# A change to a kernel

A Trainium2 kernel in Tile for eight cores. Each change is traced through the code before it is run; then its result is given, and at the end why.

## The inputs

From the reference program:

~~~python
D_MODEL = 1024
BATCH = 1
SEQ = 512
DEPTH = 1
DEC_BATCH = 1
DEC_SEQ = 256
PAST_LEN = 128
DA_HEADS = 4
DA_HEAD_DIM = 64
DA_V_DIM = 2 * DA_HEAD_DIM
DA_WIDTH = DA_HEADS * DA_V_DIM
Q_BLOCK = 128
T5_BUCKETS = 32
T5_MAX_DIST = 128
GRID_W = 64
NA_HEADS = 8
NA_HEAD_DIM = 64
NA_WIDTH = NA_HEADS * NA_HEAD_DIM
NA_ROWS_MAX = 8
NA_COLS = 16
SPLIT_SIZES = (
    DA_HEADS * 2 * DA_HEAD_DIM,
    DA_HEADS * 2 * DA_HEAD_DIM,
    DA_WIDTH,
    DA_WIDTH,
    NA_WIDTH,
    NA_WIDTH,
    NA_WIDTH,
    NA_WIDTH,
    2 * D_MODEL,
)
IN_WIDTH = 4 * DA_WIDTH + 4 * NA_WIDTH + 2 * D_MODEL
NORM_EPS = 1e-6
SUBLN_EPS = 1e-5
kernel_name = "gated_diffattn_natten_encoder"
_drawn_inputs = setup_float32
def setup_float32(seed: int = 0) -> dict:
    key = jax.random.key(0)
    ks = jax.random.split(key, 15)
    def nrm(k, shape, scale):
        return jax.random.normal(k, shape, jnp.float32) * scale
    return {
        "x_prompt": nrm(ks[0], (BATCH, SEQ, D_MODEL), 1.0),
        "x_sample": nrm(ks[1], (DEC_BATCH, DEC_SEQ, D_MODEL), 1.0),
        "t5_rel_bias": nrm(ks[2], (T5_BUCKETS, DA_HEADS), 0.5),
        "pre_norm_w": 1.0 + nrm(ks[3], (DEPTH, D_MODEL), 0.05),
        "post_norm_w": 1.0 + nrm(ks[4], (DEPTH, D_MODEL), 0.05),
        "w_in": nrm(ks[5], (DEPTH, D_MODEL, IN_WIDTH), D_MODEL ** -0.5),
        "lambda_q1": nrm(ks[6], (DEPTH, DA_HEAD_DIM), 0.1),
        "lambda_k1": nrm(ks[7], (DEPTH, DA_HEAD_DIM), 0.1),
        "lambda_q2": nrm(ks[8], (DEPTH, DA_HEAD_DIM), 0.1),
        "lambda_k2": nrm(ks[9], (DEPTH, DA_HEAD_DIM), 0.1),
        "subln_w": 1.0 + nrm(ks[10], (DEPTH, DA_V_DIM), 0.05),
        "na_rpb": nrm(ks[11], (DEPTH, NA_HEADS, 2 * NA_ROWS_MAX - 1, 2 * NA_COLS - 1), 0.5),
        "w_o_diff": nrm(ks[12], (DEPTH, DA_WIDTH, D_MODEL), DA_WIDTH ** -0.5),
        "w_o_na": nrm(ks[13], (DEPTH, NA_WIDTH, D_MODEL), NA_WIDTH ** -0.5),
        "w_out": nrm(ks[14], (DEPTH, D_MODEL, D_MODEL), D_MODEL ** -0.5),
    }
def setup_float32(seed=0):
    import zlib
    import numpy as np
    out = dict(_drawn_inputs(seed))
    spreads = {}
    factors = {'lambda_q1': 3.009, 'lambda_k2': 8.0}
    for name, (base, spread) in spreads.items():
        noise = np.random.default_rng([zlib.crc32(name.encode()), seed]).standard_normal(out[name].shape)
        drawn = base * np.exp(spread * noise) if base else spread * noise
        out[name] = jnp.asarray(drawn.astype(out[name].dtype))
    for name, factor in factors.items():
        out[name] = (out[name] * factor).astype(out[name].dtype)
    return out
def setup_inputs():
    return {k: jnp.asarray(v).astype(jnp.bfloat16) for k, v in setup_float32(0).items()}
~~~

## The kernel

This version passes the check below.

~~~python
import numpy as np
import ml_dtypes
import concourse.bass as bass
from concourse import mybir
F32 = mybir.dt.float32
BF16 = mybir.dt.bfloat16
ALU = mybir.AluOpType
ACTF = mybir.ActivationFunctionType
GROUPS = [list(range(8))]
NEG = -1.0e30
NORM_EPS = 1e-6
SUBLN_EPS = 1e-5
LAM_INIT = 0.2
def input_shard_spec():
    return {}
def _bucket_onehot():
    rel = np.arange(1024) - 511
    nb, max_exact = 16, 8
    ret = np.where(rel > 0, nb, 0)
    n = np.abs(rel)
    nf = np.maximum(n, 1).astype(np.float32)
    large = max_exact + (
        np.log(nf / np.float32(max_exact)) / np.float32(np.log(128 / max_exact)) * np.float32(nb - max_exact)
    ).astype(np.int32)
    large = np.minimum(large, nb - 1)
    bucket = ret + np.where(n < max_exact, n, large)
    return (bucket[None, :] == np.arange(32)[:, None]).astype(ml_dtypes.bfloat16)
def _col_mask():
    cq = ((127 - np.arange(128)) % 64)[:, None]
    ck = np.arange(64)[None, :]
    start = np.clip(cq - 8, 0, 48)
    return np.where((ck >= start) & (ck < start + 16), 0.0, NEG).astype(np.float32)
def _constants():
    eye = np.eye(128, dtype=np.float32)
    return np.concatenate([eye, eye[::-1], _col_mask()], axis=1).astype(ml_dtypes.bfloat16)
def _selectors():
    rows = []
    for c in range(8):
        da = 1.0 if c < 4 else 0.0
        na = 1.0 - da
        rows.append([da, na, da / 128.0, da * SUBLN_EPS + na, 0.5 * (1.0 - LAM_INIT) * da, 0.5 * na, -LAM_INIT * da + na, 0.0])
    return np.array(rows, np.float32)
def kernel(tc, ins, outs):
    nc = tc.nc
    V, S, P, T, Y = nc.vector, nc.scalar, nc.gpsimd, nc.tensor, nc.sync
    xs = [ins["x_prompt"], ins["x_sample"]]
    w_in = ins["w_in"]
    onehot_d = nc.inline_tensor(_bucket_onehot(), name="bucket_onehot")
    const_d = nc.inline_tensor(_constants(), name="const_table")
    sel_d = nc.inline_tensor(_selectors(), name="core_sel")
    flat_d = nc.dram_tensor("flat_bias", [16, 1024], BF16)
    ET = mybir.EngineType
    with (
        tc.sbuf_pool(name="const", bufs=1) as cp,
        tc.sbuf_pool(name="work", bufs=3) as wp,
        tc.psum_pool(name="ps", bufs=1) as pp,
        tc.manual_schedule(engines={ET.PE, ET.SP, ET.Activation, ET.DVE, ET.Pool}),
    ):
        nbuf = {"s": 3, "p": 2, "f": 2, "m": 1}
        def psum(tag, name, shape=(128, 512), dtype=F32):
            return pp.tile(list(shape), dtype, tag=tag, name=name, bufs=nbuf[tag])
        xt = [cp.tile([128, 1024], BF16, name=f"x{t}") for t in range(6)]
        wt = [cp.tile([128, 8, 128], BF16, name=f"wt{b}") for b in range(4)]
        wg = cp.tile([128, 8, 256], BF16, name="wg")
        def load_x(t):
            src = xs[0][0, t * 128:(t + 1) * 128, :] if t < 4 else xs[1][0, (t - 4) * 128:(t - 3) * 128, :]
            Y.dma_start(out=xt[t][:], in_=src)
        def load_w(b):
            Y.dma_start(out=wt[b][:], in_=w_in[0, :, bass.ds(base + b * 512, 128)].rearrange("(k p) c -> p k c", p=128))
        ctab = cp.tile([128, 320], BF16, name="ctab")
        S.dma_start(out=ctab[:], in_=const_d[:, :])
        ident, aident, mask = ctab[:, 0:128], ctab[:, 128:256], ctab[:, 256:320]
        wrow = cp.tile([9, 128], BF16, name="wrow")
        S.dma_start(out=wrow[0:8, :], in_=ins["pre_norm_w"][0, :].rearrange("(k p) -> k p", p=128))
        S.dma_start(out=wrow[8:9, :], in_=ins["subln_w"][0:1, :])
        t5 = cp.tile([32, 4], BF16, name="t5")
        S.dma_start(out=t5[:], in_=ins["t5_rel_bias"][:, :])
        onehot = cp.tile([32, 1024], BF16, name="onehot")
        S.dma_start(out=onehot[:], in_=onehot_d[:, :])
        for t in range(4):
            load_x(t)
        pid = Y.partition_id()
        base = (pid // 4) * 2048 + (pid % 4) * 128
        load_w(1)
        load_w(0)
        load_x(4)
        load_x(5)
        warm = cp.tile([128, 512], BF16, name="warm")
        V.memset(warm[:], 0.0)
        rp = cp.tile([8, 1024], BF16, name="rp")
        V.memset(rp[:], 0.0)
        onecol = cp.tile([128, 1], BF16, name="onecol")
        V.memset(onecol[:], 1.0)
        mhalf = cp.tile([128, 8], F32, name="mhalf")
        V.memset(mhalf[:], -0.5)
        gpid = P.partition_id()
        sel = cp.tile([128, 8], F32, name="sel")
        P.dma_start(out=sel[:], in_=sel_d[bass.ds(gpid, 1), :].to_broadcast([128, 8]))
        P.dma_start(
            out=rp[:, 48:48 + 960].rearrange("h (r c) -> h r c", c=64)[:, :, 0:31],
            in_=ins["na_rpb"][0, :, :, :],
        )
        QZ = [cp.tile([128, 768], BF16, name=f"QZ{m}") for m in range(2)]
        P.memset(QZ[0][64:128, :], 0.0)
        P.memset(QZ[1][0:64, :], 0.0)
        lam_in = cp.tile([128, 4, 64], BF16, name="lam_in")
        def load_lambda():
            for i, k in enumerate(["lambda_q1", "lambda_k1", "lambda_q2", "lambda_k2"]):
                P.dma_start(out=lam_in[:, i, :], in_=ins[k][0:1, :].to_broadcast([128, 64]))
        wps = psum("m", "warm_ps")
        def warmup(n):
            for i in range(n):
                T.matmul(wps[:], warm[:, 0:128], warm[:], start=True, stop=True)
        warmup(5)
        identf = cp.tile([128, 128], F32, name="identf")
        V.tensor_copy(identf[:], ident)
        t5d = cp.tile([32, 8], BF16, name="t5d")
        V.tensor_copy(t5d[:].rearrange("b (h m) -> b h m", m=2), t5[:].unsqueeze(2).to_broadcast([32, 4, 2]))
        wcol_ps = psum("f", "wcol_ps", (128, 1024), BF16)
        T.transpose(wcol_ps[:, 0:9], wrow[:, :], ident[0:9, 0:9])
        wcol = cp.tile([128, 9], F32, name="wcol")
        V.tensor_copy(wcol[:], wcol_ps[:, 0:9])
        flat = cp.tile([8, 1024], BF16, name="flat")
        fps = []
        for i in range(2):
            fp = psum("f", "fp")
            T.matmul(fp[0:8, :], t5d[:], onehot[:, i * 512:(i + 1) * 512], start=True, stop=True)
            fps.append(fp)
        S.activation(flat[:, 0:512], fps[0][0:8, :], ACTF.Copy)
        S.activation(flat[:, 512:1024], fps[1][0:8, :], ACTF.Copy)
        Y.dma_start(out=flat_d[0:8, :], in_=flat[:])
        Y.dma_start(out=flat_d[8:16, :], in_=rp[:])
        load_w(2)
        load_w(3)
        E = [cp.tile([128, 896], BF16, name=f"E{m}") for m in range(2)]
        for m in range(2):
            row = flat_d[bass.ds(pid * 2 + m, 1), :]
            Y.dma_start(out=E[m][:], in_=bass.AP(row.tensor, row.offset, [[1, 128], [1, 896]]))
        Y.dma_start(out=wg[:], in_=w_in[0, :, bass.ds(pid * 256 + 4096, 256)].rearrange("(k p) c -> p k c", p=128))
        isDA, isNA, msA, msB = sel[:, 0:1], sel[:, 1:2], sel[:, 2:3], sel[:, 3:4]
        hT = cp.tile([128, 8, 768], BF16, name="hT")
        ss = cp.tile([128, 6], F32, name="ss")
        rstd = cp.tile([128, 6], F32, name="rstd")
        junkA = cp.tile([128, 1024], BF16, name="junkA")
        junkV = cp.tile([128, 1024], BF16, name="junkV")
        Rb = cp.tile([128, 768], F32, name="Rb")
        tps = {}
        def xpose(t):
            g, i = t // 2, t % 2
            if i == 0:
                tps[g] = [psum("sp"[h], "tp", (128, 4, 256), BF16) for h in range(2)]
            for kt in range(8):
                T.transpose(tps[g][kt // 4][:, kt % 4, i * 128:(i + 1) * 128], xt[t][:, kt * 128:(kt + 1) * 128], ident)
        def xevac_v(g):
            V.tensor_tensor(
                hT[:, 0:4, g * 256:(g + 1) * 256], tps[g][0][:], wcol[:, 0:4].unsqueeze(2).to_broadcast([128, 4, 256]), ALU.mult
            )
        def xevac_s(g):
            for k in range(4):
                S.activation(hT[:, 4 + k, g * 256:(g + 1) * 256], tps[g][1][:, k, :], ACTF.Copy, scale=wcol[:, 4 + k:5 + k])
        def stat_s(t):
            S.activation(junkA[:], xt[t][:], ACTF.Square, accum_out=ss[:, t:t + 1])
        def stat_v(t):
            V.tensor_tensor_reduce(junkV[:], xt[t][:], xt[t][:], 1.0, 0.0, ALU.mult, ALU.add, ss[:, t:t + 1])
        def rpow(g):
            sl = slice(2 * g, 2 * g + 2)
            P.tensor_scalar(rstd[:, sl], ss[:, sl], 1.0 / 1024, NORM_EPS, ALU.mult, ALU.add)
            P.tensor_tensor(rstd[:, sl], rstd[:, sl], mhalf[:, 0:2], ALU.pow)
        def bcast_rstd(g):
            rb = psum("f", "rb", (128, 256))
            for i in range(2):
                T.transpose(rb[:, i * 128:(i + 1) * 128], rstd[:, 2 * g + i:2 * g + i + 1].to_broadcast([128, 128]), identf[:])
            V.tensor_copy(Rb[:, g * 256:(g + 1) * 256], rb[:])
        KT = cp.tile([128, 768], BF16, name="KT")
        Vm = [[cp.tile([128, 2, 128], BF16, name=f"V{m}_{p}") for p in range(3)] for m in range(2)]
        zs = cp.tile([128, 768], BF16, name="zs")
        sg = cp.tile([128, 8, 2, 96], BF16, name="sg")
        def proj(lhs, lo, n):
            ps = psum("f", "proj")
            for kt in range(8):
                T.matmul(ps[:, 0:n], lhs(kt), hT[:, kt, lo:lo + n], start=kt == 0, stop=kt == 7)
            return ps
        def qproj(lo, n):
            ps = proj(lambda kt: wt[0][:, kt, :], lo, n)
            for m in range(2):
                r = slice(64 * m, 64 * m + 64)
                V.scalar_tensor_tensor(
                    QZ[m][r, lo:lo + n].rearrange("p (t q) -> p t q", q=128)[:, :, ::-1],
                    ps[r, 0:n].rearrange("p (t q) -> p t q", q=128), 0.125,
                    Rb[r, lo:lo + n].rearrange("p (t q) -> p t q", q=128), ALU.mult, ALU.mult)
        def kproj(lo, n):
            ps = proj(lambda kt: wt[1][:, kt, :], lo, n)
            V.tensor_tensor(KT[:, lo:lo + n], ps[:, 0:n], Rb[:, lo:lo + n], ALU.mult)
        def vproj(p):
            ps = psum("f", "vps", (128, 2, 128))
            for i in range(2):
                t = 2 * p + i
                for kt in range(8):
                    T.matmul(ps[:, i, :], hT[:, kt, t * 128:(t + 1) * 128], wt[2][:, kt, :], start=kt == 0, stop=kt == 7)
            v0, v1 = Vm[0][p], Vm[1][p]
            V.tensor_tensor(v0[:], ps[:], rstd[:, 2 * p:2 * p + 2].unsqueeze(2).to_broadcast([128, 2, 128]), ALU.mult)
            P.tensor_scalar(v1[:, :, 0:64], v0[:, :, 0:64], isDA, None, ALU.mult)
            P.tensor_copy(v1[:, :, 64:128], v0[:, :, 64:128])
            P.tensor_scalar(v0[:, :, 64:128], v0[:, :, 64:128], isDA, None, ALU.mult)
        def zproj(lo, n):
            ps = proj(lambda kt: wt[3][:, kt, :], lo, n)
            zf = wp.tile([128, 512], F32, name="zf", bufs=2)
            zt = wp.tile([128, 512], F32, name="zt", bufs=2)
            V.tensor_tensor(zf[:, 0:n], ps[:, 0:n], Rb[:, lo:lo + n], ALU.mult)
            S.activation(zt[:, 0:n], zf[:, 0:n], ACTF.Tanh, scale=0.5)
            V.scalar_tensor_tensor(zs[:, lo:lo + n], zt[:, 0:n], 1.0, zf[:, 0:n], ALU.add, ALU.mult)
        def gproj(i, lo, n):
            ns = n // 64 if lo < 512 else 8
            ps = proj(lambda kt: wg[:, kt, i * 128:(i + 1) * 128], lo, n)
            gf = wp.tile([128, 512], F32, name="gf", bufs=2)
            V.tensor_tensor(gf[:, 0:n], ps[:, 0:n], Rb[:, lo:lo + n], ALU.mult)
            gt = wp.tile([128, 512], F32, name="gt", bufs=2)
            S.activation(gt[:, 0:n], gf[:, 0:n], ACTF.Tanh, scale=0.5)
            dst = sg[:, lo // 64:lo // 64 + ns, i, 0:64] if lo < 512 else sg[:, :, i, 64:96]
            P.tensor_scalar(dst, gt[:, 0:n].rearrange("p (s q) -> p s q", s=ns), 0.5, 0.5, ALU.mult, ALU.add)
        ozT = cp.tile([128, 8, 96], BF16, name="ozT")
        units = [(t, m) for t in range(6) for m in range(2)]
        state = {}
        PTs = {}
        def pe_s(u):
            t, m = units[u]
            k0, nk = (0, 512) if t < 4 else (512, 256)
            sp = psum("s", "sp")
            T.matmul(sp[:, 0:nk], QZ[m][:, t * 128:(t + 1) * 128], KT[:, k0:k0 + nk], start=True, stop=True)
            state[u] = sp
        def dve_max(u):
            t, m = units[u]
            nk = 512 if t < 4 else 256
            e0 = 384 - 128 * (t if t < 4 else t - 4)
            sp = state[u]
            nm = wp.tile([128, 1], F32, name="nm", bufs=4)
            V.tensor_tensor_reduce(sp[:, 0:nk], sp[:, 0:nk], E[m][:, e0:e0 + nk], -1.0, 3.0e38, ALU.add, ALU.min, nm[:])
            state[u] = (sp, nm)
        def act_exp(u):
            t, m = units[u]
            nk = 512 if t < 4 else 256
            sp, nm = state[u]
            pr = wp.tile([128, 512], BF16, name="pr", bufs=4)
            sm = wp.tile([128, 1], F32, name="sm", bufs=4)
            S.activation(pr[:, 0:nk], sp[:, 0:nk], ACTF.Exp, bias=nm[:], scale=-1.0, accum_out=sm[:])
            state[u] = (pr, sm)
        def dve_diag(u):
            t, m = units[u]
            pr, sm = state[u]
            rc = wp.tile([128, 1], F32, name="rc", bufs=4)
            V.reciprocal(rc[:], sm[:])
            dg = wp.tile([128, 128], BF16, name="dg", bufs=4)
            if m == 0:
                V.tensor_scalar(dg[:], aident, rc[:], None, ALU.mult)
            else:
                V.tensor_scalar(dg[:], aident, rc[:], s1[:], ALU.mult, ALU.mult)
            state[u] = (pr, dg)
        def pe_t(u):
            t, m = units[u]
            g, i = t // 2, t % 2
            pr, dg = state[u]
            if g not in PTs:
                PTs[g] = wp.tile([128, 2, 4, 256], BF16, name="PT", bufs=2)
            nkt = 4 if t < 4 else 2
            pt = psum("p", "pt", (128, 4, 128))
            for kt in range(nkt):
                T.matmul(pt[:, kt, :], pr[:, kt * 128:(kt + 1) * 128], dg[:], start=True, stop=True)
            state[u] = (pt, nkt, PTs[g][:, m, 0:nkt, i * 128:(i + 1) * 128])
        def ev_pt(u, eng):
            pt, nkt, dst = state.pop(u)
            if eng is S:
                S.activation(dst, pt[:, 0:nkt, :], ACTF.Copy)
            else:
                V.tensor_copy(dst, pt[:, 0:nkt, :])
        gstate = {}
        def pv(g):
            PT = PTs[g]
            nkt = 4 if g < 2 else 2
            kb = 0 if g < 2 else 4
            mt = psum("m", "op")
            op = mt[:, 0:256]
            for m in range(2):
                for kt in range(nkt):
                    T.matmul(op, Vm[m][(kb + kt) // 2][:, (kb + kt) % 2, :], PT[:, m, kt, :], start=m == 0 and kt == 0, stop=m == 1 and kt == nkt - 1)
            sq = wp.tile([128, 256], BF16, name="sq", bufs=2)
            S.activation(sq[:], op, ACTF.Square)
            u = wp.tile([128, 256], F32, name="u", bufs=2)
            V.scalar_tensor_tensor(u[:], op, wh[:], zs[:, g * 256:(g + 1) * 256], ALU.mult, ALU.mult)
            gstate[g] = (mt, sq, u)
        def post1(g):
            mt, sq, u = gstate[g]
            for i in range(2):
                T.matmul(mt[:, 256 + i:257 + i], sq[:, i * 128:(i + 1) * 128], onecol[:], start=True, stop=True)
            ms = wp.tile([128, 2], F32, name="ms", bufs=2)
            V.tensor_scalar(ms[:], mt[:, 256:258], msA, msB, ALU.mult, ALU.add)
            rs = wp.tile([128, 2], F32, name="rs", bufs=2)
            P.tensor_tensor(rs[:], ms[:], mhalf[:, 0:2], ALU.pow)
            gstate[g] = (mt, rs, u)
        def post2(g):
            mt, rs, u = gstate.pop(g)
            for i in range(2):
                T.transpose(mt[:, 256 + i * 128:384 + i * 128], rs[:, i:i + 1].to_broadcast([128, 128]), identf[:])
            if g < 2:
                dst, n = ozT[:, 4 * g:4 * g + 4, 0:64], 4
            else:
                dst, n = ozT[:, :, 64:96], 8
            V.tensor_tensor(dst, u[:].rearrange("p (s q) -> p s q", s=n), mt[:, 256:512].rearrange("p (s q) -> p s q", s=n), ALU.mult)
        stat_s(0)
        xpose(0)
        stat_v(1)
        xpose(1)
        rpow(0)
        xevac_v(0)
        xevac_s(0)
        stat_s(2)
        xpose(2)
        stat_v(3)
        xpose(3)
        rpow(1)
        bcast_rstd(0)
        xevac_v(1)
        xevac_s(1)
        bcast_rstd(1)
        load_lambda()
        lsum = cp.tile([128, 2], F32, name="lsum")
        ljunk = cp.tile([128, 64], F32, name="ljunk")
        lexp = cp.tile([128, 2], F32, name="lexp")
        nl = cp.tile([128, 1], F32, name="nl")
        s1 = cp.tile([128, 1], F32, name="s1")
        wh = cp.tile([128, 1], F32, name="wh")
        maskI = cp.tile([128, 64], BF16, name="maskI")
        V.tensor_scalar(wh[:], wcol[:, 8:9], sel[:, 4:5], sel[:, 5:6], ALU.mult, ALU.add)
        V.tensor_scalar(maskI[:], mask, isNA, None, ALU.mult)
        kproj(0, 512)
        qproj(0, 256)
        for m in range(2):
            Ev = E[m][:].rearrange("p (j c) -> p j c", c=64)
            V.tensor_tensor(Ev, Ev, maskI[:].unsqueeze(1).to_broadcast([128, 14, 64]), ALU.add)
        for u in range(3):
            pe_s(u)
        stat_s(4)
        dve_max(0)
        act_exp(0)
        qproj(256, 256)
        for i in range(2):
            V.tensor_tensor_reduce(
                ljunk[:], lam_in[:, 2 * i, :], lam_in[:, 2 * i + 1, :], 1.0, 0.0, ALU.mult, ALU.add, lsum[:, i:i + 1]
            )
        S.activation(lexp[:], lsum[:], ACTF.Exp)
        dve_max(1)
        act_exp(1)
        xpose(4)
        xpose(5)
        V.tensor_tensor(nl[:], lexp[:, 1:2], lexp[:, 0:1], ALU.subtract)
        V.tensor_scalar(s1[:], nl[:], isDA, sel[:, 6:7], ALU.mult, ALU.add)
        dve_diag(0)
        xevac_v(2)
        xevac_s(2)
        stat_v(5)
        rpow(2)
        fill = {
            0: [lambda: vproj(0)],
            1: [lambda: bcast_rstd(2), lambda: vproj(1)],
            2: [lambda: zproj(0, 256)],
            3: [lambda: qproj(512, 256)],
            4: [lambda: kproj(512, 256)],
            5: [lambda: zproj(256, 256)],
            6: [lambda: vproj(2)],
            7: [lambda: zproj(512, 256)],
            9: [lambda: gproj(0, 512, 256)],
            10: [lambda: gproj(1, 512, 256)],
        }
        for u in range(12):
            if u + 1 < 12:
                dve_diag(u + 1)
            pe_t(u)
            if u + 3 < 12:
                pe_s(u + 3)
            ev_pt(u, S)
            if u + 2 < 12:
                dve_max(u + 2)
                act_exp(u + 2)
            for f in fill.get(u, []):
                f()
            if u in (4, 8, 11):
                pv((u - 3) // 4)
            if u in (5, 9):
                post1((u - 5) // 4)
            if u in (6, 10):
                post2((u - 6) // 4)
        gproj(0, 0, 256)
        post1(2)
        gproj(0, 256, 256)
        post2(2)
        wo = [cp.tile([128, 4, 1024], BF16, name=f"wo{i}") for i in range(2)]
        Y.dma_start(out=wo[0][:], in_=ins["w_o_diff"][0].rearrange("(k p) c -> p k c", p=128))
        Y.dma_start(out=wo[1][:], in_=ins["w_o_na"][0].rearrange("(k p) c -> p k c", p=128))
        wout = [cp.tile([128, 4, 1024], BF16, name=f"wout{i}") for i in range(2)]
        Y.dma_start(out=wout[0][:], in_=ins["w_out"][0, 0:512, :].rearrange("(k p) c -> p k c", p=128))
        Y.dma_start(out=wout[1][:], in_=ins["w_out"][0, 512:1024, :].rearrange("(k p) c -> p k c", p=128))
        postw = cp.tile([96, 1024], BF16, name="postw")
        Y.dma_start(out=postw[:], in_=ins["post_norm_w"][0:1, :].to_broadcast([96, 1024]))
        xo = cp.tile([96, 1024], BF16, name="xo")
        Y.dma_start(out=xo[0:64, :], in_=xs[0][0, bass.ds(pid * 64, 64), :])
        Y.dma_start(out=xo[64:96, :], in_=xs[1][0, bass.ds(pid * 32, 32), :])
        ozr = cp.tile([128, 8, 96], BF16, name="ozr")
        sgr = cp.tile([128, 8, 2, 96], BF16, name="sgr")
        with tc.collective(replica_groups=GROUPS, shared_outs=[ozr[:], sgr[:]], sems=2) as cc:
            inc2 = cc.remote_dma_broadcast_einops(ozr[:], ozT[:], remote_sem=cc.sems[0], rearrange="R p S f -> S p R f")
            gproj(1, 0, 512)
            inc = cc.remote_dma_broadcast_einops(
                sgr[:].rearrange("p r i f -> p r (i f)"), sg[:].rearrange("p s i f -> p s (i f)"),
                remote_sem=cc.sems[1], rearrange="R p S f -> S p R f")
            cc.wait_inc(cc.sems[0], inc2, acquire=[ozr[:]])
            cc.wait_inc(cc.sems[1], inc, acquire=[sgr[:]])
        mT = [cp.tile([128, 4, 96], BF16, name=f"mT{i}") for i in range(2)]
        for jb in range(2):
            t1 = wp.tile([128, 4, 96], BF16, name="t1", bufs=2)
            t2 = wp.tile([128, 4, 96], BF16, name="t2", bufs=2)
            for b, tt in ((0, t1), (1, t2)):
                yp = psum("pf"[b], "yp", (128, 4, 96))
                for jj in range(4):
                    j = jb * 4 + jj
                    for kt in range(4):
                        T.matmul(yp[:, jj, :], wo[b][:, kt, j * 128:(j + 1) * 128], ozr[:, b * 4 + kt, :], start=kt == 0, stop=kt == 3)
                gsel = sgr[:, 4 * b + 2 * jb:4 * b + 2 * jb + 2, :, :].rearrange("p r i f -> p (r i) f")
                V.tensor_tensor(tt[:], yp[:], gsel, ALU.mult)
            V.tensor_tensor(mT[jb][:], t1[:], t2[:], ALU.add)
        os_ = [psum("s", "ot") for _ in range(2)]
        ssq = cp.tile([96, 2], F32, name="ssq")
        ojunk = cp.tile([96, 1024], F32, name="ojunk")
        for kt in range(8):
            for h in range(2):
                T.matmul(os_[h][0:96, :], mT[kt // 4][:, kt % 4, :], wout[kt // 4][:, kt % 4, h * 512:(h + 1) * 512], start=kt == 0, stop=kt == 7)
        for h in range(2):
            S.activation(ojunk[:, h * 512:(h + 1) * 512], os_[h][0:96, :], ACTF.Square, accum_out=ssq[:, h:h + 1])
        sst = cp.tile([96, 1], F32, name="sst")
        V.tensor_tensor(sst[:], ssq[:, 0:1], ssq[:, 1:2], ALU.add)
        V.tensor_scalar(sst[:], sst[:], 1.0 / 1024, NORM_EPS, ALU.mult, ALU.add)
        ro = cp.tile([96, 1], F32, name="ro")
        P.tensor_tensor(ro[:], sst[:], mhalf[0:96, 0:1], ALU.pow)
        y = cp.tile([96, 1024], BF16, name="y")
        yt = cp.tile([96, 1024], BF16, name="yt")
        for h in range(2):
            c = slice(h * 512, h * 512 + 512)
            V.scalar_tensor_tensor(yt[:, c], os_[h][0:96, :], ro[:], postw[:, c], ALU.mult, ALU.mult)
            V.tensor_tensor(y[:, c], yt[:, c], xo[:, c], ALU.add)
        every = cp.tile([96, 8, 1024], BF16, name="every")
        with tc.collective(replica_groups=GROUPS, shared_outs=[every[:]], sems=1) as cc:
            inc = cc.remote_dma_broadcast_einops(every[:], y[:], remote_sem=cc.sems[0], repeat="R p f -> S p R f")
            cc.wait_inc(cc.sems[0], inc, acquire=[every[:]])
        Y.dma_start(out=outs[0][0].rearrange("(c p) f -> p c f", p=64), in_=every[0:64, :, :])
        S.dma_start(out=outs[1][0].rearrange("(c p) f -> p c f", p=32), in_=every[64:96, :, :])
~~~

## The check

Each version is built for the chip and then run in the instruction-level simulator with its race detector on. The run must end, and the outputs must be finite and agree with the reference within bounds. A version can fail by a data race, a semaphore race, a deadlock, NaN or inf, wrong values, a read of memory that it has not written, or a refusal by the build. The simulator fills memory that was never written with NaN and refuses most reads of bytes that still belong to an earlier tile. Tile gives a tile its slot at its first write; tiles of one tag take their slots in the order in which the code first writes them, while other ready work may be reordered; a deadlock over slots is found when the kernel is built.

## Change 1, to the kernel above

~~~diff
--- before.py
+++ after.py
@@ -68,75 +68,77 @@
         def load_w(b):
             Y.dma_start(out=wt[b][:], in_=w_in[0, :, bass.ds(base + b * 512, 128)].rearrange("(k p) c -> p k c", p=128))
         ctab = cp.tile([128, 320], BF16, name="ctab")
+        t5 = cp.tile([32, 4], BF16, name="t5")
+        onehot = cp.tile([32, 1024], BF16, name="onehot")
+        wrow = cp.tile([9, 128], BF16, name="wrow")
+        lam_in = cp.tile([128, 4, 64], BF16, name="lam_in")
+        rp = cp.tile([8, 1024], BF16, name="rp")
+        sel = cp.tile([128, 8], F32, name="sel")
         S.dma_start(out=ctab[:], in_=const_d[:, :])
         ident, aident, mask = ctab[:, 0:128], ctab[:, 128:256], ctab[:, 256:320]
-        wrow = cp.tile([9, 128], BF16, name="wrow")
-        S.dma_start(out=wrow[0:8, :], in_=ins["pre_norm_w"][0, :].rearrange("(k p) -> k p", p=128))
-        S.dma_start(out=wrow[8:9, :], in_=ins["subln_w"][0:1, :])
-        t5 = cp.tile([32, 4], BF16, name="t5")
         S.dma_start(out=t5[:], in_=ins["t5_rel_bias"][:, :])
-        onehot = cp.tile([32, 1024], BF16, name="onehot")
         S.dma_start(out=onehot[:], in_=onehot_d[:, :])
         for t in range(4):
             load_x(t)
         pid = Y.partition_id()
         base = (pid // 4) * 2048 + (pid % 4) * 128
         load_w(1)
-        load_w(0)
-        load_x(4)
-        load_x(5)
         warm = cp.tile([128, 512], BF16, name="warm")
         V.memset(warm[:], 0.0)
-        rp = cp.tile([8, 1024], BF16, name="rp")
         V.memset(rp[:], 0.0)
         onecol = cp.tile([128, 1], BF16, name="onecol")
         V.memset(onecol[:], 1.0)
         mhalf = cp.tile([128, 8], F32, name="mhalf")
         V.memset(mhalf[:], -0.5)
-        gpid = P.partition_id()
-        sel = cp.tile([128, 8], F32, name="sel")
-        P.dma_start(out=sel[:], in_=sel_d[bass.ds(gpid, 1), :].to_broadcast([128, 8]))
+        P.dma_start(out=wrow[0:8, :], in_=ins["pre_norm_w"][0, :].rearrange("(k p) -> k p", p=128))
         P.dma_start(
             out=rp[:, 48:48 + 960].rearrange("h (r c) -> h r c", c=64)[:, :, 0:31],
             in_=ins["na_rpb"][0, :, :, :],
         )
+        P.dma_start(out=wrow[8:9, :], in_=ins["subln_w"][0:1, :])
+        gpid = P.partition_id()
+        P.dma_start(out=sel[:], in_=sel_d[bass.ds(gpid, 1), :].to_broadcast([128, 8]))
+        for i, k in enumerate(["lambda_q1", "lambda_k1", "lambda_q2", "lambda_k2"]):
+            P.dma_start(out=lam_in[:, i, :], in_=ins[k][0:1, :].to_broadcast([128, 64]))
         QZ = [cp.tile([128, 768], BF16, name=f"QZ{m}") for m in range(2)]
-        P.memset(QZ[0][64:128, :], 0.0)
-        P.memset(QZ[1][0:64, :], 0.0)
-        lam_in = cp.tile([128, 4, 64], BF16, name="lam_in")
-        def load_lambda():
-            for i, k in enumerate(["lambda_q1", "lambda_k1", "lambda_q2", "lambda_k2"]):
-                P.dma_start(out=lam_in[:, i, :], in_=ins[k][0:1, :].to_broadcast([128, 64]))
         wps = psum("m", "warm_ps")
         def warmup(n):
             for i in range(n):
                 T.matmul(wps[:], warm[:, 0:128], warm[:], start=True, stop=True)
-        warmup(5)
+        warmup(8)
+        V.memset(QZ[0][64:128, :], 0.0)
+        V.memset(QZ[1][0:64, :], 0.0)
         identf = cp.tile([128, 128], F32, name="identf")
         V.tensor_copy(identf[:], ident)
         t5d = cp.tile([32, 8], BF16, name="t5d")
-        V.tensor_copy(t5d[:].rearrange("b (h m) -> b h m", m=2), t5[:].unsqueeze(2).to_broadcast([32, 4, 2]))
-        wcol_ps = psum("f", "wcol_ps", (128, 1024), BF16)
-        T.transpose(wcol_ps[:, 0:9], wrow[:, :], ident[0:9, 0:9])
         wcol = cp.tile([128, 9], F32, name="wcol")
-        V.tensor_copy(wcol[:], wcol_ps[:, 0:9])
         flat = cp.tile([8, 1024], BF16, name="flat")
-        fps = []
-        for i in range(2):
-            fp = psum("f", "fp")
-            T.matmul(fp[0:8, :], t5d[:], onehot[:, i * 512:(i + 1) * 512], start=True, stop=True)
-            fps.append(fp)
-        S.activation(flat[:, 0:512], fps[0][0:8, :], ACTF.Copy)
-        S.activation(flat[:, 512:1024], fps[1][0:8, :], ACTF.Copy)
-        Y.dma_start(out=flat_d[0:8, :], in_=flat[:])
-        Y.dma_start(out=flat_d[8:16, :], in_=rp[:])
-        load_w(2)
-        load_w(3)
         E = [cp.tile([128, 896], BF16, name=f"E{m}") for m in range(2)]
-        for m in range(2):
-            row = flat_d[bass.ds(pid * 2 + m, 1), :]
-            Y.dma_start(out=E[m][:], in_=bass.AP(row.tensor, row.offset, [[1, 128], [1, 896]]))
-        Y.dma_start(out=wg[:], in_=w_in[0, :, bass.ds(pid * 256 + 4096, 256)].rearrange("(k p) c -> p k c", p=128))
+        def make_wcol():
+            wcol_ps = psum("f", "wcol_ps", (128, 1024), BF16)
+            T.transpose(wcol_ps[:, 0:9], wrow[:, :], ident[0:9, 0:9])
+            V.tensor_copy(wcol[:], wcol_ps[:, 0:9])
+        def bias_rows():
+            V.tensor_copy(t5d[:].rearrange("b (h m) -> b h m", m=2), t5[:].unsqueeze(2).to_broadcast([32, 4, 2]))
+            for i in range(2):
+                fp = psum("f", "fp")
+                T.matmul(fp[0:8, :], t5d[:], onehot[:, i * 512:(i + 1) * 512], start=True, stop=True)
+                if i == 0:
+                    V.tensor_copy(flat[:, 0:512], fp[0:8, :])
+                else:
+                    S.activation(flat[:, 512:1024], fp[0:8, :], ACTF.Copy)
+            Y.dma_start(out=flat_d[0:8, :], in_=flat[:])
+            Y.dma_start(out=flat_d[8:16, :], in_=rp[:])
+        def rest_of_loads():
+            load_w(0)
+            load_x(4)
+            load_x(5)
+            for m in range(2):
+                row = flat_d[bass.ds(pid * 2 + m, 1), :]
+                Y.dma_start(out=E[m][:], in_=bass.AP(row.tensor, row.offset, [[1, 128], [1, 896]]))
+            load_w(2)
+            load_w(3)
+            Y.dma_start(out=wg[:], in_=w_in[0, :, bass.ds(pid * 256 + 4096, 256)].rearrange("(k p) c -> p k c", p=128))
         isDA, isNA, msA, msB = sel[:, 0:1], sel[:, 1:2], sel[:, 2:3], sel[:, 3:4]
         hT = cp.tile([128, 8, 768], BF16, name="hT")
         ss = cp.tile([128, 6], F32, name="ss")
@@ -182,15 +184,17 @@
             return ps
         def qproj(lo, n):
             ps = proj(lambda kt: wt[0][:, kt, :], lo, n)
-            for m in range(2):
-                r = slice(64 * m, 64 * m + 64)
-                V.scalar_tensor_tensor(
-                    QZ[m][r, lo:lo + n].rearrange("p (t q) -> p t q", q=128)[:, :, ::-1],
-                    ps[r, 0:n].rearrange("p (t q) -> p t q", q=128), 0.125,
-                    Rb[r, lo:lo + n].rearrange("p (t q) -> p t q", q=128), ALU.mult, ALU.mult)
+            def ev():
+                for m in range(2):
+                    r = slice(64 * m, 64 * m + 64)
+                    V.scalar_tensor_tensor(
+                        QZ[m][r, lo:lo + n].rearrange("p (t q) -> p t q", q=128)[:, :, ::-1],
+                        ps[r, 0:n].rearrange("p (t q) -> p t q", q=128), 0.125,
+                        Rb[r, lo:lo + n].rearrange("p (t q) -> p t q", q=128), ALU.mult, ALU.mult)
+            return [ev]
         def kproj(lo, n):
             ps = proj(lambda kt: wt[1][:, kt, :], lo, n)
-            V.tensor_tensor(KT[:, lo:lo + n], ps[:, 0:n], Rb[:, lo:lo + n], ALU.mult)
+            return [lambda: V.tensor_tensor(KT[:, lo:lo + n], ps[:, 0:n], Rb[:, lo:lo + n], ALU.mult)]
         def vproj(p):
             ps = psum("f", "vps", (128, 2, 128))
             for i in range(2):
@@ -198,26 +202,34 @@
                 for kt in range(8):
                     T.matmul(ps[:, i, :], hT[:, kt, t * 128:(t + 1) * 128], wt[2][:, kt, :], start=kt == 0, stop=kt == 7)
             v0, v1 = Vm[0][p], Vm[1][p]
-            V.tensor_tensor(v0[:], ps[:], rstd[:, 2 * p:2 * p + 2].unsqueeze(2).to_broadcast([128, 2, 128]), ALU.mult)
-            P.tensor_scalar(v1[:, :, 0:64], v0[:, :, 0:64], isDA, None, ALU.mult)
-            P.tensor_copy(v1[:, :, 64:128], v0[:, :, 64:128])
-            P.tensor_scalar(v0[:, :, 64:128], v0[:, :, 64:128], isDA, None, ALU.mult)
+            def ev():
+                V.tensor_tensor(v0[:], ps[:], rstd[:, 2 * p:2 * p + 2].unsqueeze(2).to_broadcast([128, 2, 128]), ALU.mult)
+                P.tensor_scalar(v1[:, :, 0:64], v0[:, :, 0:64], isDA, None, ALU.mult)
+                P.tensor_copy(v1[:, :, 64:128], v0[:, :, 64:128])
+                P.tensor_scalar(v0[:, :, 64:128], v0[:, :, 64:128], isDA, None, ALU.mult)
+            return [ev]
         def zproj(lo, n):
             ps = proj(lambda kt: wt[3][:, kt, :], lo, n)
             zf = wp.tile([128, 512], F32, name="zf", bufs=2)
             zt = wp.tile([128, 512], F32, name="zt", bufs=2)
-            V.tensor_tensor(zf[:, 0:n], ps[:, 0:n], Rb[:, lo:lo + n], ALU.mult)
-            S.activation(zt[:, 0:n], zf[:, 0:n], ACTF.Tanh, scale=0.5)
-            V.scalar_tensor_tensor(zs[:, lo:lo + n], zt[:, 0:n], 1.0, zf[:, 0:n], ALU.add, ALU.mult)
+            def ev():
+                V.tensor_tensor(zf[:, 0:n], ps[:, 0:n], Rb[:, lo:lo + n], ALU.mult)
+                S.activation(zt[:, 0:n], zf[:, 0:n], ACTF.Tanh, scale=0.5)
+            return [ev, lambda: V.scalar_tensor_tensor(zs[:, lo:lo + n], zt[:, 0:n], 1.0, zf[:, 0:n], ALU.add, ALU.mult)]
         def gproj(i, lo, n):
             ns = n // 64 if lo < 512 else 8
             ps = proj(lambda kt: wg[:, kt, i * 128:(i + 1) * 128], lo, n)
             gf = wp.tile([128, 512], F32, name="gf", bufs=2)
-            V.tensor_tensor(gf[:, 0:n], ps[:, 0:n], Rb[:, lo:lo + n], ALU.mult)
             gt = wp.tile([128, 512], F32, name="gt", bufs=2)
-            S.activation(gt[:, 0:n], gf[:, 0:n], ACTF.Tanh, scale=0.5)
             dst = sg[:, lo // 64:lo // 64 + ns, i, 0:64] if lo < 512 else sg[:, :, i, 64:96]
-            P.tensor_scalar(dst, gt[:, 0:n].rearrange("p (s q) -> p s q", s=ns), 0.5, 0.5, ALU.mult, ALU.add)
+            def ev():
+                V.tensor_tensor(gf[:, 0:n], ps[:, 0:n], Rb[:, lo:lo + n], ALU.mult)
+                S.activation(gt[:, 0:n], gf[:, 0:n], ACTF.Tanh, scale=0.5)
+                P.tensor_scalar(dst, gt[:, 0:n].rearrange("p (s q) -> p s q", s=ns), 0.5, 0.5, ALU.mult, ALU.add)
+            return [ev]
+        def now(stages):
+            for f in stages:
+                f()
         ozT = cp.tile([128, 8, 96], BF16, name="ozT")
         units = [(t, m) for t in range(6) for m in range(2)]
         state = {}
@@ -233,23 +245,26 @@
             nk = 512 if t < 4 else 256
             e0 = 384 - 128 * (t if t < 4 else t - 4)
             sp = state[u]
-            nm = wp.tile([128, 1], F32, name="nm", bufs=4)
+            nm = wp.tile([128, 1], F32, name="nm", bufs=5)
             V.tensor_tensor_reduce(sp[:, 0:nk], sp[:, 0:nk], E[m][:, e0:e0 + nk], -1.0, 3.0e38, ALU.add, ALU.min, nm[:])
             state[u] = (sp, nm)
         def act_exp(u):
             t, m = units[u]
             nk = 512 if t < 4 else 256
             sp, nm = state[u]
-            pr = wp.tile([128, 512], BF16, name="pr", bufs=4)
-            sm = wp.tile([128, 1], F32, name="sm", bufs=4)
+            pr = wp.tile([128, 512], BF16, name="pr", bufs=5)
+            sm = wp.tile([128, 1], F32, name="sm", bufs=5)
             S.activation(pr[:, 0:nk], sp[:, 0:nk], ACTF.Exp, bias=nm[:], scale=-1.0, accum_out=sm[:])
             state[u] = (pr, sm)
+        def dve_recip(u):
+            pr, sm = state[u]
+            rc = wp.tile([128, 1], F32, name="rc", bufs=5)
+            V.reciprocal(rc[:], sm[:])
+            state[u] = (pr, rc)
         def dve_diag(u):
             t, m = units[u]
-            pr, sm = state[u]
-            rc = wp.tile([128, 1], F32, name="rc", bufs=4)
-            V.reciprocal(rc[:], sm[:])
-            dg = wp.tile([128, 128], BF16, name="dg", bufs=4)
+            pr, rc = state[u]
+            dg = wp.tile([128, 128], BF16, name="dg", bufs=5)
             if m == 0:
                 V.tensor_scalar(dg[:], aident, rc[:], None, ALU.mult)
             else:
@@ -284,15 +299,15 @@
                     T.matmul(op, Vm[m][(kb + kt) // 2][:, (kb + kt) % 2, :], PT[:, m, kt, :], start=m == 0 and kt == 0, stop=m == 1 and kt == nkt - 1)
             sq = wp.tile([128, 256], BF16, name="sq", bufs=2)
             S.activation(sq[:], op, ACTF.Square)
-            u = wp.tile([128, 256], F32, name="u", bufs=2)
-            V.scalar_tensor_tensor(u[:], op, wh[:], zs[:, g * 256:(g + 1) * 256], ALU.mult, ALU.mult)
-            gstate[g] = (mt, sq, u)
+            gstate[g] = (mt, sq)
         def post1(g):
-            mt, sq, u = gstate[g]
+            mt, sq = gstate[g]
             for i in range(2):
                 T.matmul(mt[:, 256 + i:257 + i], sq[:, i * 128:(i + 1) * 128], onecol[:], start=True, stop=True)
             ms = wp.tile([128, 2], F32, name="ms", bufs=2)
             V.tensor_scalar(ms[:], mt[:, 256:258], msA, msB, ALU.mult, ALU.add)
+            u = wp.tile([128, 256], F32, name="u", bufs=2)
+            V.scalar_tensor_tensor(u[:], mt[:, 0:256], wh[:], zs[:, g * 256:(g + 1) * 256], ALU.mult, ALU.mult)
             rs = wp.tile([128, 2], F32, name="rs", bufs=2)
             P.tensor_tensor(rs[:], ms[:], mhalf[:, 0:2], ALU.pow)
             gstate[g] = (mt, rs, u)
@@ -305,23 +320,24 @@
             else:
                 dst, n = ozT[:, :, 64:96], 8
             V.tensor_tensor(dst, u[:].rearrange("p (s q) -> p s q", s=n), mt[:, 256:512].rearrange("p (s q) -> p s q", s=n), ALU.mult)
+        make_wcol()
         stat_s(0)
         xpose(0)
         stat_v(1)
         xpose(1)
         rpow(0)
+        bias_rows()
+        rest_of_loads()
         xevac_v(0)
         xevac_s(0)
-        stat_s(2)
         xpose(2)
-        stat_v(3)
         xpose(3)
-        rpow(1)
         bcast_rstd(0)
         xevac_v(1)
         xevac_s(1)
-        bcast_rstd(1)
-        load_lambda()
+        stat_s(2)
+        stat_v(3)
+        rpow(1)
         lsum = cp.tile([128, 2], F32, name="lsum")
         ljunk = cp.tile([128, 64], F32, name="ljunk")
         lexp = cp.tile([128, 2], F32, name="lexp")
@@ -331,66 +347,93 @@
         maskI = cp.tile([128, 64], BF16, name="maskI")
         V.tensor_scalar(wh[:], wcol[:, 8:9], sel[:, 4:5], sel[:, 5:6], ALU.mult, ALU.add)
         V.tensor_scalar(maskI[:], mask, isNA, None, ALU.mult)
-        kproj(0, 512)
-        qproj(0, 256)
-        for m in range(2):
-            Ev = E[m][:].rearrange("p (j c) -> p j c", c=64)
-            V.tensor_tensor(Ev, Ev, maskI[:].unsqueeze(1).to_broadcast([128, 14, 64]), ALU.add)
-        for u in range(3):
-            pe_s(u)
-        stat_s(4)
-        dve_max(0)
-        act_exp(0)
-        qproj(256, 256)
         for i in range(2):
             V.tensor_tensor_reduce(
                 ljunk[:], lam_in[:, 2 * i, :], lam_in[:, 2 * i + 1, :], 1.0, 0.0, ALU.mult, ALU.add, lsum[:, i:i + 1]
             )
         S.activation(lexp[:], lsum[:], ACTF.Exp)
+        V.tensor_tensor(nl[:], lexp[:, 1:2], lexp[:, 0:1], ALU.subtract)
+        V.tensor_scalar(s1[:], nl[:], isDA, sel[:, 6:7], ALU.mult, ALU.add)
+        def add_mask(m):
+            Ev = E[m][:].rearrange("p (j c) -> p j c", c=64)
+            V.tensor_tensor(Ev, Ev, maskI[:].unsqueeze(1).to_broadcast([128, 14, 64]), ALU.add)
+        k1 = kproj(0, 256)
+        bcast_rstd(1)
+        now(k1)
+        now(kproj(256, 256))
+        now(qproj(0, 256))
+        xpose(4)
+        for u in range(3):
+            pe_s(u)
+        add_mask(0)
+        dve_max(0)
+        act_exp(0)
+        add_mask(1)
+        xpose(5)
+        q2 = qproj(256, 256)
         dve_max(1)
         act_exp(1)
-        xpose(4)
-        xpose(5)
-        V.tensor_tensor(nl[:], lexp[:, 1:2], lexp[:, 0:1], ALU.subtract)
-        V.tensor_scalar(s1[:], nl[:], isDA, sel[:, 6:7], ALU.mult, ALU.add)
+        now(q2)
+        xevac_v(2)
+        dve_recip(0)
+        dve_max(2)
         dve_diag(0)
-        xevac_v(2)
+        act_exp(2)
         xevac_s(2)
+        pe_s(3)
+        stat_s(4)
+        dve_recip(1)
         stat_v(5)
+        dve_diag(1)
         rpow(2)
         fill = {
-            0: [lambda: vproj(0)],
-            1: [lambda: bcast_rstd(2), lambda: vproj(1)],
+            0: [lambda: vproj(0), lambda: qproj(512, 256)],
+            1: [lambda: vproj(1), lambda: kproj(512, 256)],
             2: [lambda: zproj(0, 256)],
-            3: [lambda: qproj(512, 256)],
-            4: [lambda: kproj(512, 256)],
-            5: [lambda: zproj(256, 256)],
-            6: [lambda: vproj(2)],
-            7: [lambda: zproj(512, 256)],
+            3: [],
+            4: [lambda: zproj(256, 256)],
+            5: [lambda: vproj(2)],
+            6: [lambda: zproj(512, 256)],
+            7: [],
+            8: [],
             9: [lambda: gproj(0, 512, 256)],
             10: [lambda: gproj(1, 512, 256)],
+            11: [lambda: gproj(0, 0, 256)],
         }
+        pending = []
         for u in range(12):
-            if u + 1 < 12:
-                dve_diag(u + 1)
+            ready, pending = pending, []
             pe_t(u)
+            if u + 2 < 12:
+                dve_recip(u + 2)
             if u + 3 < 12:
-                pe_s(u + 3)
+                dve_max(u + 3)
+            if u + 2 < 12:
+                dve_diag(u + 2)
             ev_pt(u, S)
-            if u + 2 < 12:
-                dve_max(u + 2)
-                act_exp(u + 2)
-            for f in fill.get(u, []):
-                f()
+            if u + 3 < 12:
+                act_exp(u + 3)
+            if u == 1:
+                bcast_rstd(2)
+            for st in ready:
+                st[0]()
+                if len(st) > 1:
+                    pending.append(st[1:])
+            if u + 4 < 12:
+                pe_s(u + 4)
             if u in (4, 8, 11):
                 pv((u - 3) // 4)
             if u in (5, 9):
                 post1((u - 5) // 4)
             if u in (6, 10):
                 post2((u - 6) // 4)
-        gproj(0, 0, 256)
+            for f in fill.get(u, []):
+                pending.append(f())
+        for st in pending:
+            now(st)
+        gproj_a = gproj(0, 256, 256)
         post1(2)
-        gproj(0, 256, 256)
+        now(gproj_a)
         post2(2)
         wo = [cp.tile([128, 4, 1024], BF16, name=f"wo{i}") for i in range(2)]
         Y.dma_start(out=wo[0][:], in_=ins["w_o_diff"][0].rearrange("(k p) c -> p k c", p=128))
@@ -407,7 +450,7 @@
         sgr = cp.tile([128, 8, 2, 96], BF16, name="sgr")
         with tc.collective(replica_groups=GROUPS, shared_outs=[ozr[:], sgr[:]], sems=2) as cc:
             inc2 = cc.remote_dma_broadcast_einops(ozr[:], ozT[:], remote_sem=cc.sems[0], rearrange="R p S f -> S p R f")
-            gproj(1, 0, 512)
+            now(gproj(1, 0, 512))
             inc = cc.remote_dma_broadcast_einops(
                 sgr[:].rearrange("p r i f -> p r (i f)"), sg[:].rearrange("p s i f -> p s (i f)"),
                 remote_sem=cc.sems[1], rearrange="R p S f -> S p R f")
~~~

### Trace

1. Hunks in order.
- Loads: `wrow`, `rp`, `sel` and `lam_in` move up; the `wrow` and lambda loads go to the Pool queue. `load_w(0)`, `load_x(4)`, `load_x(5)`, the `E` reads, `load_w(2)`, `load_w(3)` and `wg` go into `rest_of_loads`. The QZ memsets move to Vector, and `warmup` goes to 8.
- `make_wcol` and `bias_rows` wrap the old code; one `flat` half is copied by Vector. PSUM tag "f".
- `qproj`, `kproj`, `vproj`, `zproj` and `gproj` issue their matmuls and return evacuation closures; `now` runs them. Tag "f" tiles live longer.
- `nm`, `pr`, `sm`, `rc` and `dg` go to 5 bufs; `dve_recip` is split off.
- `u` moves from `pv` to `post1`.
- Prologue reordered: `xpose(4)` before the first `pe_s`, `xpose(5)` after. Tags "s", "p" and "f".
- Main loop: look-ahead grows, evacuations are delayed one trip through `pending`, `bcast_rstd(2)` is at u == 1.
- Tail: `gproj` calls wrapped in `now`.

2. Are the moved bytes written before they are read? `rp` is memset by Vector, then its DMA fills part, then `flat_d[8:16]` reads it; Tile tracks all three. `wrow` rows 0:8 and 8:9 both come before `make_wcol()`. `sel` and the four `lam_in` loads precede `wh`, `maskI` and `lsum`. `bias_rows()` comes before `rest_of_loads()`, so `flat_d` is written before the `E` reads in code order. `V.memset(QZ[0][64:128, :], 0.0)` and its partner precede `qproj`. No missing writer.

3. Are the new operands legal? `V.tensor_copy(flat[:, 0:512], fp[0:8, :])` has Vector reading PSUM and writing bf16 in SBUF. The Trainium skill's PSUM page allows Vector reads of any dtype, and the narrow-write trouble concerns PSUM outputs only. The QZ memsets write SBUF. `V.scalar_tensor_tensor(u[:], mt[:, 0:256], wh[:], zs...)` has one PSUM tensor input. All legal.

4. Does the move of `u` into `post1` read clobbered PSUM? `post1` writes columns 256 and 257 of `mt` with start=True; the same page says `first_mm` clears bits, not data, so columns 0:256 keep the finished sum. `post2` writes 256:512 after `ms` has read. `zs` for g=0 comes from `zproj(0, 256)` at u=2: its first stage runs at u=3 and its second at u=4. `post1(0)` is at u=5. For g=1, `zproj(256, 256)` is issued at u=4, and its stages run at 5 and 6; `post1(1)` is at 9. For g=2 it is issued at 6, staged at 7 and 8, and `post1(2)` is in the tail. Closed.

5. Tag "s" has three slots (`nbuf = {"s": 3, "p": 2, "f": 2, "m": 1}`, outside the diff). First writes: tp g0, tp g1, tp g2 (from `xpose(4)`), sp0, sp1, sp2. When `pe_s(2)` comes, tp g2, sp0 and sp1 occupy the three. Can `pe_s(2)` get one while tp g2 waits for `xpose(5)`, which is later on TensorE? Vector's `dve_max(0)` and Scalar's `act_exp(0)` need only sp0 and E0, so sp0 is released without `xpose(5)`. If slots come from a pool of free ones, sp2 takes sp0's. If they strictly rotated, sp2 would want tp g2's slot, released by `xevac_v(2)`, which needs `xpose(5)`: a cycle. The kernel lines do not say which, so this stays a possible fault.

6. Tag "p": tp g0, g1, g2, then pt0. tp g2 needs g0's slot, released by `xevac_s(0)`; pt0 needs g1's, released by `xevac_s(1)`. Both are earlier. Closed.

7. Tag "f" (two slots) in the prologue. wcol_ps, fp0, fp1 and rb(0) are each evacuated before the second next. `k1 = kproj(0, 256)` holds one, rb(1) takes the other, and `V.tensor_copy(Rb...)` frees it; then `now(k1)`. `kproj(256, 256)` and `qproj(0, 256)` are evacuated at once. `q2` is held across `dve_max(1)` alone, then `now(q2)`. Both slots are free on entering the loop.

8. Tag "f" in the loop. At u=0, `ready` is empty; the fill issues `vproj(0)` (tile vps0, slot A) and `qproj(512, 256)` (tile proj, slot B). Neither is evacuated; both closures go to `pending`.
At u=1, `ready` takes those two closures. The code runs `pe_t(1)`, `dve_recip(3)`, `dve_max(4)`, `dve_diag(3)`, `ev_pt(1, S)` and `act_exp(4)`, then `if u == 1: bcast_rstd(2)`. That calls `rb = psum("f", "rb", (128, 256))`: a third "f" tile, with A and B still live.

9. Can A or B be released before rb's first write? A's last reader is `V.tensor_tensor(v0[:], ps[:], rstd...)`, and B's is the second `V.scalar_tensor_tensor` of the qproj closure. Both are emitted by `st[0]()` in `for st in ready`, after `bcast_rstd(2)`. Inside `bcast_rstd`, `V.tensor_copy(Rb[:, 512:768], rb[:])` is also emitted, so on Vector the order is: copy from rb, then vps0's evacuation, then the q evacuation. `tc.manual_schedule` lists PE and DVE among its engines, so these two queues run as written.
The cycle: rb transposes wait for a slot; a slot waits for Vector's vps0 evacuation; that stands behind Vector's rb copy; the copy waits for the rb transposes. The choice of free slot does not matter, since both are held.

10. Could Vector take vps0's evacuation first? It reads only vps0 and `rstd[:, 0:2]`, so data would allow it, but only if the manual schedule let Vector leave the written order. B's evacuation reads `Rb[:, 512:768]`, so it cannot precede the rb copy on any order. The Scalar and Pool queues hold no reader of A or B that could release them.

11. Later trips. u=2 evacuates vproj(1) and kproj(512) before zproj(0) is issued. From u=3 on at most one fill is outstanding. In the tail, gproj(0,0) is drained before `gproj(0, 256, 256)`. `zf`, `zt`, `gf` and `gt` have two bufs with at most two live. `pr` and `dg` with five bufs cover the look-ahead. No further fault there.

12. Weighing. The "f" cycle at u=1 is certain under the written order of Vector and TensorE, whereas the "s" cycle of step 5 is only possible; both have the same form. A slot deadlock is found at the build, before any value could be wrong. The remaining chance of a pass rests on Vector being allowed to reorder. The forecast is a deadlock over the two "f" slots at `bcast_rstd(2)`.

Verdict before the run: it deadlocks (chance of passing: 6 in 100).

### Result

The version deadlocked.

~~~text
concourse.bass_interp.DeadlockException: Deadlock detected!
Tile rb_443 (needed by I-444, InstMatmult from kernel.py::174) is waiting for a slot of tag 'f' of pool 'ps' (bufs=2); all of that tag's slots are held by proj_419, vps_402.
If the tiles on a line above must be live at the same time, raise bufs= for their tag or give some of them another tag.
Core 0, ins I-445, InstMatmult from kernel.py::174 deadlocked waiting for instruction I-444, InstMatmult from kernel.py::174 to start in instruction I-445
Core 0, ins I-446, InstTensorCopy from kernel.py::175 deadlocked waiting for instruction I-444, InstMatmult from kernel.py::174 to complete in instruction I-446
Core 0, ins I-446, InstTensorCopy from kernel.py::175 deadlocked waiting for instruction I-445, InstMatmult from kernel.py::174 to complete in instruction I-446
Core 0, ins I-447, InstTensorTensor from kernel.py::206 deadlocked waiting for instruction I-446, InstTensorCopy from kernel.py::175 to start in instruction I-447
Core 0, ins I-448, InstTensorScalarPtr from kernel.py::207 deadlocked waiting for instruction I-447, InstTensorTensor from kernel.py::206 to complete in instruction I-448
Core 0, ins I-449, InstTensorCopy from kernel.py::208 deadlocked waiting for instruction I-447, InstTensorTensor from kernel.py::206 to complete in instruction I-449
Core 0, ins I-449, InstTensorCopy from kernel.py::208 deadlocked waiting for instruction I-448, InstTensorScalarPtr from kernel.py::207 to start in instruction I-449
Core 0, ins I-450, InstTensorScalarPtr from kernel.py::209 deadlocked waiting for instruction I-449, InstTensorCopy from kernel.py::208 to complete in instruction I-450
Core 0, ins I-450, InstTensorScalarPtr from kernel.py::209 deadlocked waiting for instruction I-447, InstTensorTensor from kernel.py::206 to complete in instruction I-450
Core 0, ins I-451, InstTensorScalarPtr from kernel.py::190 deadlock
~~~

## Trying a fix

Steps 8 and 9 found this fault. The waiting tile `rb_443` is the tile of `bcast_rstd(2)`, and the holders `vps_402` and `proj_419` are slots A and B, with bufs=2. I-446 is the Vector copy from `rb`, and I-447 is the evacuation of `vps_402` queued behind it. A repair has to broadcast before both tiles are issued.

~~~diff
--- before.py
+++ after.py
@@ -414,5 +414,5 @@
             if u + 3 < 12:
                 act_exp(u + 3)
-            if u == 1:
+            if u == 0:
                 bcast_rstd(2)
             for st in ready:
~~~

At u == 0 both "f" slots are free, and `rpow(2)` is already issued. The copy from `rb` precedes every wait of the fill, so `vps` and `proj` get slots, and `Rb[:, 512:768]` is written before the q evacuation at u=1. TensorE now waits for `rstd` ahead of `pe_s(4)`, but its writers are all earlier and need no later matmul. Later trips evacuate before each fill. A hidden race or later fault is the remaining risk, and it looks small. Chance of passing: 91 in 100.

The patched version passed the check.

The run confirms that with `bcast_rstd(2)` at u == 0 the slots of "f" suffice and nothing hidden fails; the patched version was not run on a chip. The patch cures the fault. It gives up the broadcast's place at u=1: TensorE takes its transposes before `pe_s(4)`. "A repair has to broadcast before both tiles are issued" is false: at u=0 the call could also stand between `vproj(0)` and `qproj(512, 256)`, with one slot held.

## Why change 1 failed

The rule comes from the code and the message: a tile's first write waits for a slot of its tag, and under `manual_schedule`, which lists PE and DVE, those engines keep their written order, as the waits "to start" show. When all slots of a tag are held, the reads that free at least one of them must therefore stand neither behind the waiting write nor behind a consumer of its tile. Before change 1 each `vproj` and `qproj` evacuated its tile inside the call, so `bcast_rstd(2)` found "f" free.

On a chip. The build stops while the instructions are being ordered, so no program exists and nothing reaches a chip.

The trace in hindsight. Steps 8 and 9 decided it. Step 11 is false in "From u=3 on at most one fill is outstanding": u=5 ends with two entries in `pending`, the second stage of `zproj(256, 256)` and `vproj(2)`. The "f" count is unharmed, since that second stage reads only `zt` and `zf`. Step 5's open doubt, strict rotation of "s", is settled: the patched version, with "s" unchanged, passes. Step 10's doubt on Vector reordering is settled by the message's waits "to start". Step 1 is false in that the lambda loads "go to the Pool queue": `load_lambda` already issued them with `P.dma_start`, and the change only moves them up. Step 7 says `q2` is held "across `dve_max(1)` alone", but `act_exp(1)` also stands between `q2 = qproj(256, 256)` and `now(q2)`; it takes no "f" tile, so the count there holds.

To carry over. When evacuations of a PSUM tag are postponed to a later trip, count the tiles of that tag still held at each new first write, and, where they fill every slot, check that the reads which free at least one of them do not stand behind that write or its own consumer on an engine kept in written order.
